# A change to a kernel

A Trainium2 kernel in raw Bass. Each change is traced through the code before it is run; then its result is given, and at the end why.

## The inputs

From the reference program:

~~~python
D_MODEL = 1024
BATCH = 1
SEQ = 256
DEPTH = 1
DEC_BATCH = 8
DEC_SEQ = 1
PAST_LEN = 2048
PAGE_SIZE = 128
CONV_DIM = D_MODEL
CONV_W = 3
HEAD_DIM = 64
N_HEADS = D_MODEL // HEAD_DIM
N_KV = max(N_HEADS // 8, 1)
GROUP = N_HEADS // N_KV
WINDOW = 128
ATTN_BLOCK = 128
ATTN_SCALE = HEAD_DIM ** -0.5
N_BUCKETS = 32
MAX_DISTANCE = 128
NEG_INF = -1e30
N_EXPERTS = 32
TOP_K = 4
D_EXPERT = D_MODEL
SWIGLU_ALPHA = 1.702
SWIGLU_LIMIT = 7.0
MOE_BLOCK = 128
EPS = 1e-5
IN_SPLITS = (CONV_DIM, CONV_DIM, CONV_DIM, N_HEADS * HEAD_DIM, N_KV * HEAD_DIM, N_KV * HEAD_DIM, D_MODEL, D_MODEL)
IN_DIM = sum(IN_SPLITS)
kernel_name = 'hybrid_shortconv_swa_moe_step'
_drawn_inputs = setup_inputs
def setup_inputs(seed: int = 0) -> dict:
    key = jax.random.key(seed)
    ks = jax.random.split(key, 24)
    def nrm(k, shape, s):
        return jax.random.normal(k, shape, jnp.float32) * s
    win_buf = min(WINDOW, PAST_LEN)
    return {
        'x_prompt': nrm(ks[0], (BATCH, SEQ, D_MODEL), 1.0),
        'x_sample': nrm(ks[1], (DEC_BATCH, DEC_SEQ, D_MODEL), 1.0),
        'state_conv': nrm(ks[2], (DEPTH, DEC_BATCH, CONV_W - 1, CONV_DIM), 1.0),
        'cache_k_win': nrm(ks[3], (DEPTH, DEC_BATCH, win_buf, N_KV, HEAD_DIM), 1.0),
        'cache_v_win': nrm(ks[4], (DEPTH, DEC_BATCH, win_buf, N_KV, HEAD_DIM), 1.0),
        'rel_bias': nrm(ks[5], (N_BUCKETS, N_HEADS), 0.5),
        'attn_norm_w': 1.0 + nrm(ks[6], (DEPTH, D_MODEL), 0.01),
        'w_in': nrm(ks[7], (DEPTH, D_MODEL, IN_DIM), D_MODEL ** -0.5),
        'conv_w': nrm(ks[8], (DEPTH, CONV_W, CONV_DIM), CONV_W ** -0.5),
        'q_norm_w': 1.0 + nrm(ks[9], (DEPTH, HEAD_DIM), 0.01),
        'k_norm_w': 1.0 + nrm(ks[10], (DEPTH, HEAD_DIM), 0.01),
        'sinks': nrm(ks[11], (DEPTH, N_HEADS), 0.5),
        'w_out': nrm(ks[12], (DEPTH, D_MODEL, D_MODEL), D_MODEL ** -0.5),
        'ffn_norm_w': 1.0 + nrm(ks[13], (DEPTH, D_MODEL), 0.01),
        'w_router': nrm(ks[14], (DEPTH, D_MODEL, N_EXPERTS), D_MODEL ** -0.5),
        'b_router': nrm(ks[15], (DEPTH, N_EXPERTS), 0.01),
        'w_up': nrm(ks[16], (DEPTH, N_EXPERTS, D_MODEL, 2 * D_EXPERT), D_MODEL ** -0.5),
        'b_up': nrm(ks[17], (DEPTH, N_EXPERTS, 2 * D_EXPERT), 0.01),
        'w_down': nrm(ks[18], (DEPTH, N_EXPERTS, D_EXPERT, D_MODEL), D_EXPERT ** -0.5),
        'b_down': nrm(ks[19], (DEPTH, N_EXPERTS, D_MODEL), 0.01),
    }
def setup_inputs(seed=0):
    import zlib
    import numpy as np
    out = dict(_drawn_inputs(seed))
    spreads = {}
    factors = {'q_norm_w': 8.0,
     'k_norm_w': 4.485,
     'sinks': 41.36,
     'b_up': 8.0,
     'b_down': 8.0,
     'b_router': 2.928}
    for name, (base, spread) in spreads.items():
        noise = np.random.default_rng([zlib.crc32(name.encode()), seed]).standard_normal(out[name].shape)
        drawn = base * np.exp(spread * noise) if base else spread * noise
        out[name] = __import__('jax').numpy.asarray(drawn.astype(out[name].dtype))
    for name, factor in factors.items():
        out[name] = (out[name] * factor).astype(out[name].dtype)
    return out
~~~

## The kernel

This version passes the check below. Parts that the changes do not touch are left out, as marked.

~~~python
from contextlib import ExitStack
import numpy as np
import concourse.bass as bass
from concourse import mybir
from concourse.alu_op_type import AluOpType as ALU
F32 = mybir.dt.float32
BF16 = mybir.dt.bfloat16
I32 = mybir.dt.int32
ACT = mybir.ActivationFunctionType
AX = mybir.AxisListType
D = 1024
SEQ, DEC = 256, 8
NT = SEQ + DEC
KT = D // 128
# ... lines 15 to 18 left out
NE, TOPK = 32, 4
FF = 1024
EPS = 1e-5
NEG = -1e30
ALPHA, LIMIT = 1.702, 7.0
TOK = [(0, 128), (128, 128), (256, DEC)]
CAP = 64
PASSES = -(-NT // CAP)
PAIRS = NE // 2
SLOTS = 6
SLOT = 4096
W_IN_CHUNKS, W_OUT_CHUNKS = 13, 2
FIRST_CHUNKS = W_IN_CHUNKS + W_OUT_CHUNKS
# ... lines 32 to 55 stand in the diff
    p = np.arange(128)
    c[:, C_ID:C_ID + 128] = np.eye(128)
    c[:, C_BLK:C_BLK + 128] = (p[:, None] // HD) == (p[None, :] // HD)
    c[:, C_TRI:C_TRI + 128] = p[:, None] < p[None, :]
    c[:, C_ONE:C_ONE + 128] = 1.0
    c[:, C_IOTA:C_IOTA + CAP + 1] = np.arange(CAP + 1)
# ... lines 62 to 75 left out
    for c, (kind, half) in enumerate(groups):
# ... lines 77 to 83 left out
    after = {n: [] for n in range(len(TILES))}
# ... lines 85 to 120 left out
FILL, _n = {}, 0
for _s in STEPS + BRANCH + [("x_turn", n) for n in range(4)]:
    _n += FILLS_OF.get(_s[0], 1)
    FILL[_s] = _n
PRE_FILLS = _n
# ... lines 126 to 138 left out
    def __init__(self, sem, base=0):
        self.sem, self.n = sem, base
# ... lines 141 to 143 left out
def build(nc, x_prompt, x_sample, state_conv, cache_k, cache_v, rel_bias, attn_norm_w, w_in, conv_w, q_norm_w,
          k_norm_w, sinks, w_out, ffn_norm_w, w_router, b_router, w_up, b_up, w_down, b_down, consts,
          y_prompt, y_sample, conv_prompt, k_prompt, v_prompt, conv_sample, k_sample, v_sample):
    with ExitStack() as ctx:
        def sb(name, shape, dt=F32):
            return ctx.enter_context(nc.sbuf_tensor(name, shape, dt))
        def sem(name):
            return ctx.enter_context(nc.semaphore(name))
        ring = sb("ring", [128, SLOTS, SLOT])
        x = sb("x", [128, 3, D])
        hn = sb("hn", [128, 3, D])
        cst = sb("cst", [128, C_N])
# ... lines 156 to 176 left out
        class Area:
            def __init__(self, at):
                self.at = at
            def take(self, n):
                self.at += n
                assert self.at <= AREA
                return area[:, self.at - n:self.at]
# ... lines 184 to 202 left out
        xrow = conv_row
        xsT = hn[:, 2, :].rearrange("p (k s) -> p k s", k=KT)
        late = x[:, 2, :]
        xs_row = keys[96:96 + DEC, :]
        bias_up = keys.bitcast(BF16)
        BASE = 2 * KT * NT - SLOT
        at = [BASE + n * SLOT for n in range(4)]
        single = [area[:, at[2]:at[2] + SLOT], area[:, at[3]:at[3] + SLOT]]
        raw_up = area[:, at[3]:at[3] + 2 * FF]
        raw_down = area[:, at[3] + 2 * FF:at[3] + 3 * FF]
        two = Area(at[2])
# ... lines 214 to 223 stand in the diff
        lin = two.take(FF).rearrange("p (e f) -> p e f", e=2)
        sig = two.take(FF).rearrange("p (e f) -> p e f", e=2)
        hn_low = two.take(FF).bitcast(BF16).rearrange("p (m d) -> p m d", m=2)
        assert two.at == at[3] + SLOT
        bias_down = two.take(D // 2).bitcast(BF16)
        sel = two.take(64).bitcast(BF16).rearrange("p (e s) -> p e s", e=2)
# ... lines 230 to 233 left out
        def unit(u):
            if u < SLOTS // 2:
                return ring[:, 2 * u:2 * u + 2, :].rearrange("p a n -> p (a n)")
            return area[:, at[0]:at[0] + 2 * SLOT]
# ... lines 238 to 241 left out
        def first_place(j):
            if j in SINGLE:
                return single[SINGLE[j]]
            u, half = FIRST_PLACE[j] // 2, FIRST_PLACE[j] % 2
            return unit(u)[:, SLOT * half:SLOT * half + SLOT]
# ... lines 247 to 262 left out
        zeros = table.rearrange("p h s -> p (h s)")[:, 0:256].bitcast(BF16)
        rev_sb = prob.rearrange("p h s -> p (h s)")[0:NH, 0:3 * WIN]
        rev_down = prob.rearrange("p h s -> p (h s)")[0:NH, 3 * WIN:4 * WIN]
        ident = cst[:, C_ID:C_ID + 128]
# ... lines 267 to 272 stand in the diff
        vecs_loaded = sem("vecs_loaded")
        rb_loaded = sem("rb_loaded")
        fnorm_loaded = sem("fnorm_loaded")
        sink_loaded = sem("sink_loaded")
        ring_full = [sem(f"ring_full{s}") for s in range(SLOTS)]
        ring_free = sem("ring_free")
        first_loaded = [sem(f"first_loaded{j}") for j in range(2 * PAIR_CHUNKS)]
        unit_half = [sem(f"unit_half{u}") for u in range(UNITS_KEPT)]
        unit_full = [sem(f"unit_full{u}") for u in range(UNITS_KEPT)]
# ... lines 282 to 285 left out
        misc_free = sem("misc_free")
# ... lines 287 to 317 left out
        turned = sem("turned")
# ... lines 319 to 324 left out
        sig_used = sem("sig_used")
# ... lines 326 to 345 left out
        glu_ready = sem("glu_ready")
        sig_ready = sem("sig_ready")
        a_ready = sem("a_ready")
        aT_full = sem("aT_full")
        aT_ready = sem("aT_ready")
        down_done = sem("down_done")
# ... lines 352 to 357 left out
        y_low = sem("y_low")
        hn_high = sem("hn_high")
        hn_rest = sem("hn_rest")
# ... lines 361 to 366 stand in the diff
            return pB[:, n, 0:256] if n < 2 else pA[:, 512 * n:512 * n + 256]
        block = ctx.enter_context(nc.Block())
        def w_in_chunk(c):
# ... lines 370 to 382 left out
        def _(sp):
            sp.dma_start(x[:, 0, :], x_prompt[0, 0:128, :]).then_inc(x_loaded[0], 16)
            sp.dma_start(x[0:DEC, 2, :], x_sample.rearrange("b t d -> (b t) d")).then_inc(x_loaded[2], 16)
# ... lines 386 to 388 left out
            sp.dma_start(rb[:], rel_bias).then_inc(rb_loaded, 16)
            for c in range(FIRST_CHUNKS):
                if c >= SLOTS:
                    sp.wait_ge(ring_free, c - SLOTS + 1)
                if c < W_IN_CHUNKS:
                    parts = w_in_chunk(c)
                else:
# ... lines 396 to 398 left out
                    parts = [(dst[:, t:t + 4], wo[:, t:t + 4]) for t in (0, 4)]
                for dst, src in parts:
                    sp.dma_start(dst, src).then_inc(ring_full[place(c)], 16)
            up = w_up.rearrange("(i e) (q p r) n -> e q i p (r n)", e=2, p=128, r=ROWS)
            down = w_down.rearrange("(i e) (p r) n -> e i p (r n)", e=2, p=128)
            def rows_of(b, i):
                src = up[b // 2, b % 2, bass.ds(i, 1)] if b < UP_CHUNKS else down[b - UP_CHUNKS, bass.ds(i, 1)]
                return src.rearrange("a p n -> (a p) n")
            def whole(b, i, turn):
                u = UNIT[turn % UNITS_KEPT]
                sp.dma_start(unit(u), rows_of(b, i)).then_inc(unit_full[u], 16)
            def half(b, i, turn, h):
                u = UNIT[turn % UNITS_KEPT]
                f = slice(SLOT * h, SLOT * h + SLOT)
                sp.dma_start(unit(u)[:, f], rows_of(b, i)[:, f]).then_inc((unit_half, unit_full)[h][u], 16)
            def pair(pairs2, odd, i):
                for b in range(PAIR_CHUNKS):
                    turn = (ODD if odd else EVEN) + b
# ... lines 417 to 435 stand in the diff
                sp.dma_start(first_place(j), rows_of(j // 2, 0)[:, f]).then_inc(first_loaded[j], 16)
# ... lines 437 to 443 stand in the diff
            for b in range(PAIR_CHUNKS):
                turn = PAIR_CHUNKS + b
                freed = turn - UNITS_KEPT
                for h in range(2):
                    if freed < PAIR_CHUNKS:
                        sp.wait_ge(ring_free, PAIR1_FREED + 2 * freed + h + 1)
                    elif h == 0:
                        sp.wait_ge(ring_free, LOOP_FREED + freed + 1)
                    half(b, 2, turn, h)
            with sp.Fori(1, PAIRS // 2 - 1) as h:
                pair(h, 1, h * 2 + 1)
                pair(h + 1, 0, h * 2 + 2)
# ... lines 456 to 481 stand in the diff
                           state_conv.rearrange("b j d -> (b j) d")).then_inc(state_loaded, 16)
            pool.wait_ge(misc_free, FILL["bias_table", 0])
            pool.dma_start(rev_dram[:, :], rev_sb).then_inc(rev_stored, 16)
# ... lines 485 to 487 left out
            pool.dma_start(fnorm[:].rearrange("p (q r) -> p q r", r=ROWS),
                           ffn_norm_w.rearrange("(q p r) -> p q r", p=128, r=ROWS)).then_inc(fnorm_loaded, 16)
# ... lines 490 to 496 left out
            pool.wait_ge(misc_free, FILL["h_cols", 0])
# ... lines 498 to 503 left out
            pool.wait_ge(misc_free, FILL["v_rows", 0])
# ... lines 505 to 508 left out
            pool.wait_ge(misc_free, FILL["k_rows", 0])
# ... lines 510 to 513 left out
            pool.wait_ge(misc_free, FILL["conv_rows", 1])
            pool.dma_start(conv_prompt[0, 0], conv_row[0:2, :]).then_inc(stored, 16)
            pool.dma_start(conv_sample[0, :, 1, :], conv_row[2:2 + DEC, :]).then_inc(stored, 16)
            pool.wait_ge(misc_free, FILL["values", 3])
# ... lines 518 to 522 left out
        def _(act):
# ... lines 524 to 527 left out
            act.dma_start(cst[:], consts).then_inc(consts_loaded, 16)
# ... lines 529 to 535 left out
            nc.scalar.activation(hn[:, 1, :], x[:, 1, :], ACT.Copy, scale=stat[:, 9:10]).then_inc(h1_ready, 1)
# ... lines 537 to 548 left out
            for what, a in STEPS:
# ... lines 550 to 579 left out
                elif what == "turn":
# ... lines 581 to 584 left out
                    for b in range(blocks):
                        ins = nc.scalar.activation(probT[:, b].rearrange("p h q -> p (h q)"),
                                                   pA[:, b * 1024:(b + 1) * 1024], ACT.Copy)
                    ins.then_inc(probT_ready, 1)
                elif what == "split":
                    raw, parts = ((raw_up, bias_up), (raw_down, bias_down))[a % 2]
                    if a < 2:
# ... lines 592 to 594 left out
                        nc.scalar.activation(parts[0:96, :], raw[0:96], ACT.Copy).then_inc(bias_cast, 1)
                        continue
                    act.wait_ge(bias_left, a - 1)
                    for j in range(a // 2, 3):
                        rows_ = slice(32 * j, 32 * j + 32)
                        ins = nc.scalar.activation(parts[rows_, :], raw[rows_], ACT.Copy)
                    ins.then_inc(bias_cast, 1)
# ... lines 602 to 605 left out
            halves = norms = 0
            for what, a in BRANCH:
                if what == "out":
                    a, half = a
                    r = TOK[a][1]
                    for h in ((0, 1) if a == 2 else (half,)):
                        halves += 1
                        act.wait_ge(x_added, halves)
                        f = slice(512 * h, 512 * h + 512)
                        ins = nc.scalar.activation(hn[0:r, a, f], x[0:r, a, f], ACT.Square,
                                                   accum_out=stat[0:r, 2 * a + h:2 * a + h + 1])
                    if h == 1:
                        ins.then_inc(norm_sq, 1)
                elif what == "rms":
# ... lines 620 to 624 left out
                    nc.scalar.activation(hn[0:r, a, :], x[0:r, a, :], ACT.Copy,
                                         scale=stat[0:r, 12 + a:13 + a]).then_inc(hn_ready, 1)
# ... lines 627 to 631 left out
            for n in (1, 3):
                act.wait_ge(first_full, n + 1)
                f = slice(256 * n, 256 * n + 256)
                nc.scalar.activation(xrow[:, f], first_xs(n), ACT.Copy).then_inc(first_rows_act, 1)
            def hn_split(n):
# ... lines 637 to 639 left out
                    act.wait_ge(hn_parts, n)
                nc.scalar.activation(hn_two[:, 0], src, ACT.Copy).then_inc(hn_high, 1)
                act.wait_ge(hn_rest, n + 1)
                nc.scalar.activation(hn_two[:, 1], src, ACT.Copy).then_inc(hn_mid, 1)
# ... lines 644 to 664 stand in the diff
                nc.scalar.activation(y_pair[64:128, 0:512], pB[0:64, 1, :], ACT.Copy).then_inc(y_ready, 1)
                if kind in ("whole", "over"):
                    return
                act.wait_ge(gate_col_ready, g + 1)
                act.wait_ge(y_ready, g + 1)
                for h in range(2):
                    f = slice(512 * h, 512 * h + 512)
                    if h:
                        act.wait_ge(y_ready_dve, g + 1)
                    nc.scalar.activation(y_parts[:, 0, f], y_pair[:, f], ACT.Copy, scale=gate_col).then_inc(y_high, 1)
                for h in range(2):
# ... lines 676 to 682 stand in the diff
            pair(PAIRS - 1, "whole")
            act.wait_ge(flag_ready, 1)
            over = act.value_load(flag[0:1, 0:1], min_val=0, max_val=1)
            with act.If(over > 0):
# ... lines 687 to 690 left out
        def _(dve):
            V = nc.vector
            step = Count(dve_step)
            def link(ins):
                ins.then_inc(dve_step, 1)
                dve.wait_ge(dve_step, step.next())
# ... lines 697 to 712 left out
            V.tensor_scalar(stat[:, 4:6], stat[:, 0:2], 1.0 / D, EPS, ALU.mult, ALU.add).then_inc(norm_in, 1)
# ... lines 714 to 716 left out
            V.tensor_scalar(hn[:, 0, :], x[:, 0, :], stat[:, 8:9], None, ALU.mult).then_inc(h_ready, 1)
# ... lines 718 to 726 left out
            freed = 0
            for what, a in STEPS:
# ... lines 729 to 791 left out
                elif what == "qknorm":
# ... lines 793 to 795 left out
                    ins = V.scalar_tensor_tensor(out=dst, in0=dst, scalar=cols[:, w:w + 1], in1=rt[:],
                                                 op0=ALU.mult, op1=ALU.mult)
                    if a == 0:
                        link(ins)
                        ins = V.tensor_copy(kR[:], kT[:, 0:SEQ][:, ::-1])
# ... lines 801 to 825 left out
                elif what == "bias":
# ... lines 827 to 832 left out
                    for kv in range(NKV):
                        ins = V.scalar_tensor_tensor(
# ... lines 835 to 848 left out
                elif what == "norm":
# ... lines 850 to 853 left out
                    for h in range(8):
                        ins = V.tensor_scalar(prob[:, h, 0:keys], prob[:, h, 0:keys], stat[:, 40 + h:41 + h], None,
# ... lines 856 to 888 left out
                elif what == "split" and a < SPLITS - 2:
                    raw, parts = ((raw_up, bias_up), (raw_down, bias_down))[a % 2]
                    dve.wait_ge(bias_cast, a + 1)
                    for j in range(a // 2 + 1, 3):
                        rows_ = slice(32 * j, 32 * j + 32)
                        ins = V.tensor_tensor(raw[rows_], raw[rows_], parts[rows_, :], ALU.subtract)
# ... lines 895 to 900 left out
            for k in range(KT):
                ins = V.tensor_scalar(w_router_sb[:, k, :], w_router_sb[:, k, :],
# ... lines 903 to 912 left out
            for what, a in BRANCH:
                if what == "out":
                    a, half = a
                    r = TOK[a][1]
                    for h in ((0, 1) if a == 2 else (half,)):
# ... lines 918 to 927 left out
                        for j in range(4):
                            ins = V.tensor_tensor(xs, pB[32 * j:32 * j + DEC, h, :], xs, ALU.add)
# ... lines 930 to 957 left out
                elif what == "count":
# ... lines 959 to 965 left out
                    if a == 0:
# ... lines 967 to 969 left out
                        for j in range(3):
                            ins = V.tensor_scalar(s_pos[32 * j:32 * j + DEC, 0:NE], t32[0:DEC, 2, :], -1.0, None, ALU.add)
# ... lines 972 to 1005 left out
            for n in (0, 2):
                dve.wait_ge(first_full, n + 1)
                f = slice(256 * n, 256 * n + 256)
                V.tensor_copy(xrow[:, f], first_xs(n)).then_inc(first_rows, 1)
                if n == 0:
                    dve.wait_ge(fnorm_loaded, 16)
                for k in (n, n + 1):
                    V.tensor_tensor(xsT[:, 2 * k:2 * k + 2, :], misc_bank()[:, 0:256].rearrange("p (k s) -> p k s", k=2),
                                    fw[:, 2 * k:2 * k + 2, :], ALU.mult).then_inc(misc_free, 1)
# ... lines 1015 to 1039 left out
            def pair(g, i, kind):
# ... lines 1041 to 1043 left out
                def link(ins):
                    nonlocal n
                    n += 1
                    ins.then_inc(dve_step, 1)
                    dve.wait_ge(dve_step, LINKS * g + (step0 + n))
                def bank(k):
                    dve.wait_ge(misc_full, base + (k + 1))
# ... lines 1051 to 1064 stand in the diff
                                    .to_broadcast([128, 3, 2, CAP]), ALU.mult).then_inc(gpick_ready, 1)
                    dve.wait_ge(gpick_ready, g + 1)
                    picks(pick if kind == "first" else loop_pick, pos[:, :, bass.ds((g + 1) * 2, 2)]).then_inc(pick_ready, 1)
                    s_picks(s_pos[0:96, bass.ds((g + 1) * 2, 2)]).then_inc(s_pick_ready, 1)
                def add(k, m, h):
# ... lines 1070 to 1086 stand in the diff
                def y_split():
                    for h in range(2):
                        f = slice(512 * h, 512 * h + 512)
                        dve.wait_ge(y_high, 2 * g + (h + 1))
                        V.scalar_tensor_tensor(out=y_pair[:, f], in0=y_pair[:, f], scalar=gate_col, in1=y_parts[:, 0, f],
                                               op0=ALU.mult, op1=ALU.subtract).then_inc(y_rest, 1)
                    for h in range(2):
                        f = slice(512 * h, 512 * h + 512)
                        dve.wait_ge(y_mid, 2 * g + (h + 1))
                        V.tensor_tensor(y_parts[:, 2, f], y_pair[:, f], y_parts[:, 1, f], ALU.subtract).then_inc(y_low, 1)
                def hn_split(n):
                    m, h = HN_HALVES[n]
                    src = hn[:, m, 512 * h:512 * h + 512]
                    dve.wait_ge(hn_high, n + 1)
                    V.tensor_tensor(src, src, hn_two[:, 0], ALU.subtract).then_inc(hn_rest, 1)
                    dve.wait_ge(hn_mid, n + 1)
                    V.tensor_tensor(hn_part(m, 2, h), src, hn_two[:, 1], ALU.subtract).then_inc(hn_low_ready, 1)
# ... lines 1104 to 1109 stand in the diff
                        add(k, *OUTPUTS[k])
                    activate(0)
                    add_sample(4)
                    next_picks()
# ... lines 1114 to 1116 left out
                    if kind != "last":
                        gathered(0, bank(5)).then_inc(misc_free, 1)
                        activate(1)
                        select(i + 1)
                        gathered(1, bank(6)).then_inc(misc_free, 1)
                        pick_rows(7)
                        x_turned(0, bank(8)).then_inc(misc_free, 1)
                        y_last()
                        x_turned(1, bank(9)).then_inc(misc_free, 1)
# ... lines 1126 to 1135 left out
                elif kind == "first":
                    activate(0)
                    V.tensor_reduce(stat[:, 60:61], bank(0)[:, 0:NE], AX.X, ALU.max).then_inc(misc_free, 1)
                    dve.wait_ge(misc_free, base + 1)
                    V.tensor_scalar(flag_f32[:], stat[0:1, 60:61], float(CAP), None, ALU.is_gt).then_inc(total_over, 1)
# ... lines 1141 to 1145 left out
                    for half in range(2):
                        gathered(half, bank(1 + half)).then_inc(misc_free, 1)
                    pick_rows(3)
                    for half in range(2):
                        x_turned(half, bank(4 + half)).then_inc(misc_free, 1)
                    y_last()
                    y_split()
                else:
# ... lines 1154 to 1158 left out
                    for half in range(2):
                        gathered(half, bank(half)).then_inc(misc_free, 1)
                    gate_rows(2)
                    for half in range(2):
                        x_turned(half, bank(3 + half)).then_inc(misc_free, 1)
# ... lines 1164 to 1168 left out
            pair(0, 0, "first")
            pair(1, 1, "second")
            with dve.Fori(2, PAIRS - 1) as i:
                pair(i, i, "steady")
            pair(PAIRS - 1, PAIRS - 1, "last")
# ... lines 1174 to 1180 stand in the diff
                with dve.Fori(1, PASSES) as q:
                    with dve.Fori(0, PAIRS) as i:
                        pair(q * PAIRS + i, i, "over")
        @block.tensor
        def _(pe):
# ... lines 1186 to 1190 left out
            def matmul(out, w, m, start=True, stop=True):
                return pe.matmul(out, w, m, start=start, stop=stop, skip_group_check=True)
            def tr(out, src):
                return pe.transpose(out, src, ident[0:src.shape[0], 0:src.shape[0]])
# ... lines 1195 to 1207 left out
            for what, a in STEPS:
                if what == "vectors":
                    tr(misc_bank()[:, 0:V_N], rows[0:V_N, :]).then_inc(misc_full, 1)
                elif what == "bias_table":
                    pe.wait_ge(rb_loaded, 16)
                    matmul(misc_bank()[0:NH, 0:128], rb[:], cst[0:NBUCKET, C_BUCKET:C_BUCKET + 128]).then_inc(misc_full, 1)
# ... lines 1214 to 1217 left out
                elif what == "tile":
# ... lines 1219 to 1221 left out
                    if a == 0:
                        pe.wait_ge(misc_free, FILL["h_cols", 0])
# ... lines 1224 to 1456 left out
            def gather(b, half, freed=False, parts=True):
                f = slice(512 * half, 512 * half + 512)
                for m in range(2):
                    chosen = (loop_pick if parts else pick)[:, m].rearrange("p e s -> p (e s)")
                    for c in range(3 if parts else 1):
                        mm = matmul(b[:], chosen, hn_part(m, c, half) if parts else hn[:, m, f],
                                    start=(m == c == 0), stop=False)
                        if freed and m == c == 0:
                            mm.then_inc(ring_free, 1)
                matmul(b[:], s_pick[0:96].rearrange("p e s -> p (e s)"),
                       s_parts[0:96, f], start=False).then_inc(misc_full, 1)
            def x_turn(b, half, freed=False):
                for k in range(4 * half, 4 * half + 4):
                    o = 128 * (k % ROWS)
                    mm = tr(b[:, o:o + 128], xrow[:, 512 * half + k % ROWS:512 * half + 512:ROWS])
                    if freed and k == 4 * half:
                        mm.then_inc(ring_free, 1)
                mm.then_inc(misc_full, 1)
            pe.wait_ge(bias_cast, SPLITS)
            def pair(g, pairs2, odd, kind, halves=False, pair1=False):
                first, last = kind == "first", kind == "last"
                base = {"first": PRE_FILLS, "over": OVER_BASE + PAIR_FILLS * g}.get(kind, PAIR_BASE + PAIR_FILLS * g)
                parity = {"first": PRE_FILLS, "over": OVER_BASE}.get(kind, PAIR_BASE) % 2
                def bank(k):
                    pe.wait_ge(misc_free, base + (k - 1))
                    return pM[:, (parity + k) % 2, :]
# ... lines 1483 to 1489 stand in the diff
                    if (last or halves) and h == 0:
# ... lines 1491 to 1497 stand in the diff
                    return j in FIRST_PLACE if first else pair1 or j % 2 == 1
                def columns_of(w, a, n):
                    w = w.rearrange("p (g a c) -> p g a c", a=2, c=2 * ROWS)
# ... lines 1501 to 1504 left out
                def up(j, freed=False):
                    e = j // UP_CHUNKS
                    c = j % UP_CHUNKS
                    if first and e == 0:
                        if c == 1:
                            first_turn(2)
                            first_turn(3)
                        pe.wait_ge(misc_free, FILL["x_turn", c])
                    elif j in (0, 2):
                        pe.wait_ge(misc_free, base - 1 + j // 2)
                    w = loaded(j)
                    for k in (2 * c, 2 * c + 1):
                        row = w[:, 2048 * (k % 2):2048 * (k % 2) + 2048]
                        for n in range(2):
                            for a in range(2):
                                mm = matmul(up_out(e, a, n), xsT[:, k, 64 * e:64 * e + 64], columns_of(row, a, n),
# ... lines 1521 to 1526 stand in the diff
                        mm.then_inc(ring_free, 1)
                def biases(e):
                    if e == 0:
                        pe.wait_ge(sel_ready, g + 1)
                    if not first:
# ... lines 1532 to 1535 left out
                    for a in range(2):
                        matmul(pB[64 * a:64 * a + 64, e, :], sel[0:96, e, :], bias_down[0:96, 512 * a:512 * a + 512],
                               stop=False)
                def act_turn(e, freed=False):
# ... lines 1540 to 1559 stand in the diff
                        mm.then_inc(ring_free, 1)
                def gate_turn(b, freed=False):
                    pe.wait_ge(gpick_ready, g + 1)
                    for m, (t0, r) in enumerate(TOK):
                        mm = tr(b[:, t0:t0 + r], gpick[0:r, m].rearrange("p e s -> p (e s)"))
                        if freed and m == 0:
                            mm.then_inc(ring_free, 1)
                    mm.then_inc(misc_full, 1)
                def scatter(k):
# ... lines 1569 to 1572 left out
                    for c in range(3):
                        mm = matmul(b[0:r, :], pickT[:, t0:t0 + r], y_parts[:, c, 512 * h:512 * h + 512],
                                    start=(c == 0), stop=(c == 2))
                    mm.then_inc(misc_full, 1)
                def scatter_sample(b, freed=False, parts=True):
                    for c in range(3 if parts else 1):
# ... lines 1579 to 1588 stand in the diff
                def own_scatters(k):
                    for n, (m, h) in enumerate(OUTPUTS):
                        b = bank(k + n)
# ... lines 1592 to 1594 left out
                        matmul(b[0:r, :], gateT[:, t0:t0 + r], y_pair[:, 512 * h:512 * h + 512]).then_inc(misc_full, 1)
# ... lines 1596 to 1598 left out
                if kind in ("steady", "last"):
# ... lines 1600 to 1614 left out
                    if not last:
# ... lines 1616 to 1618 left out
                        gather(bank(5), 0)
                    up(7)
                    if not last:
                        if pair1:
                            pe.wait_ge(hn_parts, 4)
# ... lines 1624 to 1634 stand in the diff
                    else:
                        pe.wait_ge(misc_free, base + 6)
                        own_scatters(6)
                        scatter_sample(bank(10), freed=True, parts=False)
                elif first:
                    up(0)
                    biases(0)
                    for j in (1, 2, 3):
                        up(j)
                    assert fills.n == PRE_FILLS, fills.n
# ... lines 1645 to 1661 stand in the diff
                        x_turn(bank(4 + half), half)
                else:
                    up(0)
                    biases(0)
# ... lines 1666 to 1694 left out
            with pe.If(over > 0):
                pe.wait_ge(pick_ready, PAIRS + 1)
                pe.wait_ge(s_pick_ready, PAIRS + 1)
# ... lines 1698 to 1728 left out
~~~

## The check

Each version is built for the chip and then run in the instruction-level simulator with its race detector on. The run must end, and the outputs must be finite and agree with the reference within bounds. A version can fail by a data race, a semaphore race, a deadlock, NaN or inf, wrong values, a read of memory that it has not written, or a refusal by the build. The simulator fills memory that was never written with NaN and refuses most reads of bytes that still belong to an earlier tile.

## Change 1, to the kernel above

~~~diff
--- before.py
+++ after.py
@@ -32,24 +32,25 @@
 ROWS = 4
 UP_CHUNKS, DOWN_CHUNKS = 4, 2
 PAIR_CHUNKS = UP_CHUNKS + DOWN_CHUNKS
-SINGLE = {2: 1, 7: 0}
-FIRST_PLACE = {0: 0, 1: 1, 3: 2, 4: 3, 5: 4, 6: 5, 8: 6, 9: 7, 10: 0, 11: 1}
-FIRST_ORDER = [0, 7, 1, 3, 2, 4, 9, 5, 6, 8, 10, 11]
-FREED = {j: FIRST_CHUNKS + n + 1 for n, j in enumerate(FIRST_PLACE)}
+SINGLE = {10: 0, 11: 1}
+FIRST_PLACE = {0: 0, 1: 1, 2: 2, 3: 3, 4: 4, 5: 5, 6: 6, 7: 7, 8: 0, 9: 1}
+FIRST_ORDER = [0, 10, 1, 2, 11, 3, 7, 4, 5, 6, 8, 9]
+HALF_FREED = FIRST_CHUNKS + 1
+FREED = {j: HALF_FREED + n + 1 for n, j in enumerate(FIRST_PLACE)}
 UNIT = [1, 2, 3, 0]
 UNITS_KEPT = len(UNIT)
 ODD, EVEN = 0, -PAIR_CHUNKS
 assert 2 * PAIR_CHUNKS % UNITS_KEPT == 0
 PAIRS2_TURNS = 2 * PAIR_CHUNKS // UNITS_KEPT
 HALF_PAIRS = (1, 2)
-PAIR1_FREED = FIRST_CHUNKS + len(FIRST_PLACE)
+PAIR1_FREED = HALF_FREED + len(FIRST_PLACE)
 LOOP_FREED = PAIR1_FREED + 2 * PAIR_CHUNKS - PAIR_CHUNKS
 def place(c):
     return (c + 3) % SLOTS
 def filled(c):
     return 32 * sum(n % SLOTS == c % SLOTS for n in range(c + 1))
 XIN, BG, CG, QC, KC_, VC_, GC, GA = 0, 1024, 2048, 3072, 4096, 4224, 4352, 5376
-C_ID, C_BLK, C_TRI, C_ONE, C_IOTA, C_BUCKET, C_SEL, C_HEAD, C_N = 0, 128, 256, 384, 512, 577, 705, 739, 867
+C_ID, C_IOTA, C_SEL, C_BLK, C_TRI, C_ONE, C_BUCKET, C_HEAD, C_N = 0, 128, 193, 227, 355, 483, 611, 739, 867
 V_ANORM, V_FNORM, V_CONV, V_QN, V_KN, V_N = 0, 8, 16, 40, 41, 42
 def constants():
     c = np.zeros((128, C_N), np.float32)
@@ -214,10 +215,14 @@
         aT = two.take(512).rearrange("p (r s) -> p r s", r=ROWS)
         y_pair = two.take(D)
         y_parts = two.take(3 * D // 2).bitcast(BF16).rearrange("p (c d) -> p c d", c=3)
-        pickT = two.take(NT // 2).bitcast(BF16)
+        pickT = two.take((SEQ + 32) // 2).bitcast(BF16)
+        sample_out = two.take(D // 4)
         gate_col = two.take(1)
+        early_aT = cst[:, C_BLK:C_BLK + 512].rearrange("p (r s) -> p r s", r=ROWS)
+        early_glu, early_lin = xrow[:, 0:FF // 2], xrow[:, FF // 2:FF]
         hn_two = two.take(512).bitcast(BF16).rearrange("p (c d) -> p c d", c=2)
-        gateT = hn_two.rearrange("p c d -> p (c d)").bitcast(F32)[:, 0:NT]
+        gateT = hn_two.rearrange("p c d -> p (c d)").bitcast(F32)[:, 0:SEQ + 32]
+        last_aT = y_parts.rearrange("p c d -> p (c d)").bitcast(F32)[:, 0:512].rearrange("p (r s) -> p r s", r=ROWS)
         assert two.at <= at[3]
         two.at = at[3]
         glu = two.take(FF).rearrange("p (e f) -> p e f", e=2)
@@ -267,6 +272,7 @@
         pA = ctx.enter_context(nc.psum_tensor("pA", [128, 2048], F32))
         pB = ctx.enter_context(nc.psum_tensor("pB", [128, 2, 512], F32))
         pM = ctx.enter_context(nc.psum_tensor("pM", [128, 2, 512], F32))
+        early_sig = pM[:, (PRE_FILLS + 1) % 2, :]
         rev_dram = nc.dram_tensor("rev_scratch", (NH, 3 * WIN), F32, kind="Internal")
         x_loaded = [sem(f"x_loaded{m}") for m in range(3)]
         consts_loaded = sem("consts_loaded")
@@ -361,6 +367,7 @@
         hn_mid = sem("hn_mid")
         hn_low_ready = sem("hn_low_ready")
         hn_parts = sem("hn_parts")
+        last_piece = [sem("last_piece0"), sem("last_piece1")]
         stored = sem("stored")
         final_stored = sem("final_stored")
         def first_xs(n):
@@ -417,19 +424,25 @@
                     sp.wait_ge(ring_free, 2 * PAIR_CHUNKS * pairs2 + (LOOP_FREED + turn - UNITS_KEPT + 1))
                     whole(b, i, turn)
             for j in FIRST_ORDER:
-                if j == 7:
+                if j == 10:
                     sp.wait_ge(misc_free, FILL["values", 3])
                     sp.wait_ge(misc_free, FILL["conv_rows", 1])
                     sp.wait_ge(bias_loaded[0], 48)
                     sp.wait_ge(bias_loaded[1], 48)
-                elif j == 2:
+                elif j == 11:
                     sp.wait_ge(bias_cast, SPLITS)
+                elif j == 7:
+                    sp.wait_ge(sig_used, 2 * KT)
+                elif j == 6:
+                    sp.wait_ge(misc_free, FILL["logits", 1])
+                elif j == 8:
+                    for h in range(2):
+                        sp.wait_ge(ring_free, HALF_FREED + h)
+                        f = slice(SLOT // 2 * h, SLOT // 2 * h + SLOT // 2)
+                        sp.dma_start(first_place(j)[:, f], rows_of(j // 2, 0)[:, f]).then_inc(first_loaded[j], 16)
+                    continue
                 elif j == 9:
-                    sp.wait_ge(sig_used, 2 * KT)
-                elif j == 8:
-                    sp.wait_ge(misc_free, FILL["logits", 1])
-                elif j >= 10:
-                    sp.wait_ge(ring_free, FREED[j - 10])
+                    sp.wait_ge(ring_free, FREED[1])
                 else:
                     sp.wait_ge(ring_free, max(c for c in range(FIRST_CHUNKS) if place(c) == FIRST_PLACE[j]) + 1)
                 f = slice(SLOT * (j % 2), SLOT * (j % 2) + SLOT)
@@ -437,7 +450,7 @@
             for b in range(PAIR_CHUNKS):
                 for h in range(2):
                     if b < UNITS_KEPT:
-                        sp.wait_ge(ring_free, FREED[((3, 4), (5, 6), (8, 9), (10, 11))[b][h]])
+                        sp.wait_ge(ring_free, FREED[2 + 2 * b + h])
                     else:
                         sp.wait_ge(ring_free, PAIR1_FREED + 2 * (b - UNITS_KEPT) + h + 1)
                     half(b, 1, b, h)
@@ -456,26 +469,34 @@
             for b in range(PAIR_CHUNKS):
                 turn = 2 * PAIR_CHUNKS * (PAIRS // 2 - 1) + ODD + b
                 sp.wait_ge(ring_free, LOOP_FREED + turn - UNITS_KEPT + 1)
-                for h in range(2):
-                    half(b, PAIRS - 1, turn, h)
+                half(b, PAIRS - 1, turn, 0)
+                if b < PAIR_CHUNKS - 1:
+                    half(b, PAIRS - 1, turn, 1)
+            u = UNIT[turn % UNITS_KEPT]
+            for (a, c), signal in zip(((4, 6), (6, 7), (7, 8)), (last_piece[0], last_piece[1], unit_full[u])):
+                f = slice(D * a, D * c)
+                sp.dma_start(unit(u)[:, f], rows_of(PAIR_CHUNKS - 1, PAIRS - 1)[:, f]).then_inc(signal, 16)
             def store(fills):
                 for k, (m, h) in enumerate(OUTPUTS):
                     f = slice(512 * h, 512 * h + 512)
                     sp.wait_ge(misc_free, fills + k + 1)
                     sp.dma_start(y_prompt[0, 128 * m:128 * m + 128, f], x[:, m, f]).then_inc(final_stored, 16)
                 sp.wait_ge(misc_free, fills + len(OUTPUTS) + 1)
-                sp.dma_start(y_sample.rearrange("b t d -> (b t) d"), xs_row).then_inc(final_stored, 16)
+                for q in range(4):
+                    f = slice(256 * q, 256 * q + 256)
+                    sp.dma_start(y_sample.rearrange("b t d -> (b t) d")[:, f],
+                                 sample_out[32 * q:32 * q + DEC, :]).then_inc(final_stored, 16)
             store(MAIN_FILLS - 5)
             sp.wait_ge(flag_ready, 1)
             over = sp.value_load(flag[0:1, 0:1], min_val=0, max_val=1)
-            sp.wait_ge(final_stored, 80)
+            sp.wait_ge(final_stored, 16 * 8)
             with sp.If(over > 0):
                 with sp.Fori(1, PASSES) as q:
                     with sp.Fori(0, PAIRS // 2) as h:
                         pair(q * (PAIRS // 2) + h, 0, h * 2)
                         pair(q * (PAIRS // 2) + h, 1, h * 2 + 1)
                 store(OVER_BASE + PAIR_FILLS * PAIRS * PASSES - 5)
-                sp.wait_ge(final_stored, 160)
+                sp.wait_ge(final_stored, 16 * 16)
         @block.gpsimd
         def _(pool):
             pool.dma_start(conv_row[0:2 * DEC, :],
@@ -644,21 +665,26 @@
                 act.wait_ge(hn_low_ready, n + 1)
                 nc.scalar.activation(src.bitcast(BF16), hn_two.rearrange("p c d -> p (c d)"), ACT.Copy).then_inc(hn_parts, 1)
             def pair(g, kind):
+                turned = (early_aT if kind == "first" else aT).rearrange("p r s -> p (r s)")
                 for e in range(2):
                     if kind == "second" and e == 0:
                         hn_split(0)
                         hn_split(1)
                     act.wait_ge(glu_ready, 2 * g + (e + 1))
-                    nc.scalar.activation(sig[:, e, :], glu[:, e, :], ACT.Sigmoid, scale=ALPHA).then_inc(sig_ready, 1)
+                    nc.scalar.activation(early_sig if kind == "first" else sig[:, e, :],
+                                         early_glu if kind == "first" else glu[:, e, :],
+                                         ACT.Sigmoid, scale=ALPHA).then_inc(sig_ready, 1)
                     if e == 0:
                         if kind == "second":
                             hn_split(2)
                             hn_split(3)
                         act.wait_ge(aT_full, 2 * g + 1)
-                        nc.scalar.activation(aT.rearrange("p r s -> p (r s)"), pA[:, 0:512], ACT.Copy).then_inc(aT_ready, 1)
+                        nc.scalar.activation(turned, pA[:, 0:512], ACT.Copy).then_inc(aT_ready, 1)
                 act.wait_ge(aT_full, 2 * g + 2)
-                nc.scalar.activation(aT.rearrange("p r s -> p (r s)"), pA[:, 1024:1536], ACT.Copy).then_inc(aT_ready, 1)
-                act.wait_ge(down_done, 2 * g + 1)
+                if kind == "whole":
+                    turned = last_aT.rearrange("p r s -> p (r s)")
+                nc.scalar.activation(turned, pA[:, 1024:1536], ACT.Copy).then_inc(aT_ready, 1)
+                act.wait_ge(down_done, 2 * g + (2 if kind == "first" else 1))
                 nc.scalar.activation(y_pair[0:64, 0:512], pB[0:64, 0, :], ACT.Copy)
                 nc.scalar.activation(y_pair[0:64, 512:1024], pB[64:128, 0, :], ACT.Copy)
                 act.wait_ge(down_done, 2 * g + 2)
@@ -676,7 +702,7 @@
                     f = slice(512 * h, 512 * h + 512)
                     act.wait_ge(y_rest, 2 * g + (h + 1))
                     nc.scalar.activation(y_parts[:, 1, f], y_pair[:, f], ACT.Copy).then_inc(y_mid, 1)
-            pair(0, "steady")
+            pair(0, "first")
             pair(1, "second")
             with act.Fori(2, PAIRS - 1) as i:
                 pair(i, "steady")
@@ -1051,14 +1077,16 @@
                     return pM[:, (parity + k) % 2, :]
                 u = pA[:].rearrange("p (e f two) -> p two e f", e=2, two=2)
                 def activate(e):
+                    gl, li, si = glu[:, e, :], lin[:, e, :], sig[:, e, :]
+                    if kind == "first":
+                        gl, li, si = early_glu, early_lin, early_sig
                     dve.wait_ge(up_done, 2 * g + (e + 1))
-                    V.tensor_scalar(glu[:, e, :], u[:, 0, e], LIMIT, None, ALU.min).then_inc(glu_ready, 1)
-                    link(V.tensor_scalar(lin[:, e, :], u[:, 1, e], -LIMIT, LIMIT, ALU.max, ALU.min))
+                    V.tensor_scalar(gl, u[:, 0, e], LIMIT, None, ALU.min).then_inc(glu_ready, 1)
+                    link(V.tensor_scalar(li, u[:, 1, e], -LIMIT, LIMIT, ALU.max, ALU.min))
                     dve.wait_ge(glu_ready, 2 * g + (e + 1))
-                    link(V.scalar_tensor_tensor(out=lin[:, e, :], in0=lin[:, e, :], scalar=1.0, in1=glu[:, e, :],
-                                                op0=ALU.add, op1=ALU.mult))
+                    link(V.scalar_tensor_tensor(out=li, in0=li, scalar=1.0, in1=gl, op0=ALU.add, op1=ALU.mult))
                     dve.wait_ge(sig_ready, 2 * g + (e + 1))
-                    V.tensor_tensor(lin[:, e, :], lin[:, e, :], sig[:, e, :], ALU.mult).then_inc(a_ready, 1)
+                    V.tensor_tensor(li, li, si, ALU.mult).then_inc(a_ready, 1)
                 def next_picks():
                     dve.wait_ge(pick_ready, g + 1)
                     V.tensor_tensor(gpick, pick if kind in ("first", "second") else loop_pick, gate[:, :, bass.ds(i * 2, 2)].unsqueeze(3)
@@ -1070,17 +1098,17 @@
                     xo = x[:, m, 512 * h:512 * h + 512]
                     V.tensor_tensor(xo, bank(k), xo, ALU.add).then_inc(misc_free, 1)
                 def add_sample(k):
-                    b = bank(k)
-                    for q in range(4):
-                        xo = xs_row[:, 256 * q:256 * q + 256]
-                        ins = V.tensor_tensor(xo, b[32 * q:32 * q + DEC, 0:256], xo, ALU.add)
-                    ins.then_inc(misc_free, 1)
+                    V.tensor_tensor(sample_out, bank(k)[:, 0:256], sample_out, ALU.add).then_inc(misc_free, 1)
                 def gate_rows(k):
-                    V.tensor_copy(gateT, bank(k)[:, 0:NT]).then_inc(misc_free, 1)
+                    if kind == "last":
+                        V.memset(gateT[:, NT:], 0.0)
+                    V.tensor_copy(gateT[:, 0:NT], bank(k)[:, 0:NT]).then_inc(misc_free, 1)
                 def pick_rows(k):
                     b = bank(k)[:, 0:NT]
+                    if kind == "first":
+                        V.memset(pickT[:, NT:], 0.0)
                     V.tensor_reduce(gate_col, b, AX.X, ALU.max).then_inc(gate_col_ready, 1)
-                    V.tensor_scalar(pickT, b, 0.0, None, ALU.is_gt).then_inc(misc_free, 1)
+                    V.tensor_scalar(pickT[:, 0:NT], b, 0.0, None, ALU.is_gt).then_inc(misc_free, 1)
                 def y_last():
                     dve.wait_ge(down_done, 2 * g + 2)
                     V.tensor_copy(y_pair[64:128, 512:1024], pB[64:128, 1, :]).then_inc(y_ready_dve, 1)
@@ -1104,6 +1132,8 @@
                 if kind in ("steady", "second", "last"):
                     dve.wait_ge(misc_free, base)
                     if kind == "second":
+                        for q in range(4):
+                            V.tensor_copy(sample_out[32 * q:32 * q + DEC, :], xs_row[:, 256 * q:256 * q + 256])
                         hn_split(0)
                         hn_split(1)
                     for k in range(4):
@@ -1174,7 +1204,7 @@
             dve.wait_ge(flag_ready, 1)
             over = dve.value_load(flag[0:1, 0:1], min_val=0, max_val=1)
             with dve.If(over > 0):
-                dve.wait_ge(final_stored, 80)
+                dve.wait_ge(final_stored, 16 * 8)
                 for k in range(REGATHER):
                     dve.wait_ge(misc_full, MAIN_FILLS + k + 1)
                     (gathered, x_turned)[k // 2](k % 2, pM[:, (MAIN_FILLS + k) % 2, :]).then_inc(misc_free, 1)
@@ -1483,7 +1513,7 @@
                 def loaded(j):
                     b, h = j // 2, j % 2
                     if first:
-                        pe.wait_ge(first_loaded[j], 16)
+                        pe.wait_ge(first_loaded[j], 32 if j == 8 else 16)
                         return first_place(j)
                     turn = (ODD if odd else EVEN) + b
                     u = UNIT[turn % UNITS_KEPT]
@@ -1491,7 +1521,7 @@
                         n = 1 + len(HALF_PAIRS) * PAIR_CHUNKS // UNITS_KEPT if last else 1
                         at_ = turn if last else PAIR_CHUNKS * (g - 1) + b
                         pe.wait_ge(unit_half[u], 16 * (n + at_ // UNITS_KEPT))
-                    elif last or halves or h == 0:
+                    elif not (last and j == 11) and (last or halves or h == 0):
                         pe.wait_ge(unit_full[u], 16 * PAIRS2_TURNS * pairs2 + 16 * (turn // UNITS_KEPT + 1))
                     return unit(u)[:, SLOT * h:SLOT * h + SLOT]
                 def frees(j):
@@ -1521,6 +1551,8 @@
                                             start=(k == 0), stop=(k == KT - 1))
                                 if freed and k == 2 * c and n == a == 0:
                                     mm.then_inc(ring_free, 1)
+                        if first and j == k == 0:
+                            mm.then_inc(ring_free, 1)
                     if c == UP_CHUNKS - 1:
                         mm.then_inc(up_done, 1)
                     elif frees(j):
@@ -1540,20 +1572,30 @@
                     pe.wait_ge(a_ready, 2 * g + (e + 1))
                     for r in range(ROWS):
                         o = 1024 * e + 128 * r
-                        mm = tr(pA[:, o:o + 128], lin[:, e, r:512:ROWS])
+                        mm = tr(pA[:, o:o + 128], (early_lin if first else lin[:, e, :])[:, r:512:ROWS])
                         if freed and r == 0:
                             mm.then_inc(ring_free, 1)
                     mm.then_inc(aT_full, 1)
-                def down(e, h):
+                def down(e, h, freed=False):
                     if h == 0:
                         pe.wait_ge(aT_ready, 2 * g + (e + 1))
                     j = 2 * UP_CHUNKS + 2 * e + h
                     w = loaded(j)
+                    rows_T = early_aT if first else last_aT if last and e == 1 else aT
                     for r in range(ROWS):
+                        if last and e == h == 1 and r < 3:
+                            if r != 1:
+                                pe.wait_ge(last_piece[r // 2], 16)
+                        elif last and e == h == 1:
+                            turn = ODD + j // 2
+                            pe.wait_ge(unit_full[UNIT[turn % UNITS_KEPT]],
+                                       16 * PAIRS2_TURNS * pairs2 + 16 * (turn // UNITS_KEPT + 1))
                         for a in range(2):
                             o = 1024 * r + 512 * a
-                            mm = matmul(pB[64 * a:64 * a + 64, e, :], aT[:, r, 64 * h:64 * h + 64], w[:, o:o + 512],
+                            mm = matmul(pB[64 * a:64 * a + 64, e, :], rows_T[:, r, 64 * h:64 * h + 64], w[:, o:o + 512],
                                         start=False, stop=(h == 1 and r == ROWS - 1))
+                            if freed and r == a == 0:
+                                mm.then_inc(ring_free, 1)
                     if h == 1:
                         mm.then_inc(down_done, 1)
                     elif frees(j):
@@ -1579,10 +1621,10 @@
                         for q in range(4):
                             f = slice(256 * q, 256 * q + 256)
                             if parts:
-                                mm = matmul(b[32 * q:32 * q + DEC, 0:256], pickT[:, SEQ:NT], y_parts[:, c, f],
+                                mm = matmul(b[32 * q:32 * q + 32, 0:256], pickT[:, SEQ:], y_parts[:, c, f],
                                             start=(c == 0), stop=(c == 2))
                             else:
-                                mm = matmul(b[32 * q:32 * q + DEC, 0:256], gateT[:, SEQ:NT], y_pair[:, f])
+                                mm = matmul(b[32 * q:32 * q + 32, 0:256], gateT[:, SEQ:], y_pair[:, f])
                             if freed and c == q == 0:
                                 mm.then_inc(ring_free, 1)
                     mm.then_inc(misc_full, 1)
@@ -1624,11 +1666,14 @@
                         gather(bank(6), 1, freed=True)
                     gate_turn(bank(5 if last else 7), freed=last)
                     down(0, 0)
-                    down(0, 1)
-                    act_turn(1, freed=True)
-                    if not last:
+                    if last:
+                        act_turn(1)
+                        down(0, 1)
+                    else:
+                        down(0, 1)
+                        act_turn(1, freed=True)
                         x_turn(bank(8), 0)
-                    down(1, 0)
+                    down(1, 0, freed=last)
                     down(1, 1)
                     if not last:
                         x_turn(bank(9), 1, freed=True)
@@ -1645,17 +1690,18 @@
                     totals(bank(0))
                     up(4, freed=True)
                     biases(1)
-                    for j in (5, 6, 7):
-                        up(j)
+                    up(5)
                     act_turn(0)
-                    down(0, 0)
+                    up(6)
+                    up(7)
+                    down(0, 0, freed=True)
                     down(0, 1)
                     act_turn(1, freed=True)
-                    down(1, 0)
                     next_gather_ready()
                     gather(bank(1), 0, parts=False)
+                    down(1, 0)
+                    gather(bank(2), 1, parts=False)
                     down(1, 1)
-                    gather(bank(2), 1, freed=True, parts=False)
                     gate_turn(bank(3))
                     pe.wait_ge(misc_free, base + 3)
                     for half in range(2):
~~~

### Trace

1. The diff in order.
 - Constants: down chunks 10 and 11 of the first pair go to `single`. Places 0..7, then 0 and 1, hold chunks 0..9. `HALF_FREED` adds one `ring_free` count. The `cst` columns are reordered.
 - Buffers: `pickT` grows to 288 columns. New names are `sample_out`, `early_aT` (in `cst`), `early_glu` and `early_lin` (in `xrow`), `last_aT` (in `y_parts`), `early_sig` (a `pM` bank) and `last_piece`.
 - SP: first-pair waits change, chunk 8 loads in two halves, the final chunk's second half in three pieces, and `y_sample` in four stores (counts 128 and 256).
 - ACT: early buffers for "first", `last_aT`, and a later `down_done` wait.
 - DVE: early buffers in `activate`, `add_sample` on 128 partitions, tail memsets, four copies in "second".
 - PE: half-free increment, moved turns, gathers and downs, 32-row sample scatters.

2. Area. From `at[2]`, in fp32 words: aT 512, y_pair 1536, y_parts 3072, pickT 3216, sample_out 3472, gate_col 3473, hn_two 3985. That is within 4096, so `assert two.at <= at[3]` holds. `gateT` needs 288 of 512 words.

3. Do the reordered constants overlap? ID 0–128, IOTA 65 columns to 193, SEL 34 to 227, BLK 355, TRI 483, ONE 611, BUCKET 739, HEAD 867. They do not. `early_aT` covers 227–739, so it destroys BLK, TRI, ONE and BUCKET. ACT writes it after `aT_full` 1, which follows `totals(bank(0))` and every earlier PE read, and follows DVE's `a_ready`. The bodies of `totals` and of the count steps are left out, but they sit before that point. Picks need IOTA, and transposes need ID; both stay outside.

4. Placement and SP waits. The old order 0,7,1,3,2,4,9,5,6,8,10,11 maps place for place to the new 0,10,1,2,11,3,7,4,5,6,8,9. The `values`/`bias_loaded` wait still guards `single[0]`, `bias_cast` still guards `single[1]`, `sig_used` place 7, and `logits` place 6. No wait went to another buffer.

5. `ring_free` in the first pair, counted from 15. up(0) after k=0 gives 16, and its end 17. up(1) gives 18, up(2) 19. up(4)'s first matmul gives 20 for chunk 3, and its end 21. up(5) gives 22, up(6) 23. `down(0, 0, freed=True)` gives 24 for chunk 7, its end 25 for chunk 8, and `act_turn(1, freed=True)` 26 for chunk 9. `PAIR1_FREED` is 16+10=26, which agrees. `FREED[j]` = 17+j agrees for each. Chunks 10 and 11 free nothing, and gather's old `freed=True` is gone. The Trainium skill's TensorE page states that MATMULs complete in program order, so the first matmul of the next block proves the previous reads.

6. Chunk 8. Columns 0:2048 of place 0 load at count 16, when row k=0 has been read; columns 2048:4096 load at 17. Both DMAs raise `first_loaded[8]`, and PE waits for 32, the full sum, so completion order is irrelevant. Pair 1: b=0 goes to unit 1 with FREED[2],[3], b=1 to unit 2 with 4,5, b=2 to unit 3 with 6,7, and b=3 to unit 0 with 8,9. Right places.

7. Chunk 10 now lives in `single[0]` until down(1,0). Who writes there earlier? aT is replaced by `early_aT`. `y_pair` is written after `down_done` 2 (the changed wait). `pick_rows(3)` calls `bank(3)` before its memset, and gate_turn follows down(1,1) on PE. `sample_out` and `hn_two` come in "second", after `y_last` and ACT's `down_done` wait. Chunk 11 covers glu, lin, sig and hn_low; "first" uses none of the first three, and `hn_low` is written in "second". Closed.

8. `early_lin` is single. Can activate(1) overwrite it under act_turn(0)? It waits for `up_done` 2, from up(7), issued after act_turn(0). `early_glu`: DVE has waited for `sig_ready` 1 before. Both lie in `xrow`: x_turn 2 and 3 read it inside up(1), before `up_done` 1. `gathered` rewrites it after gather(bank(1)), which follows act_turn(1).

9. `early_sig` is bank (PRE_FILLS+1)%2, which is bank(1), last used by x_turn 3. DVE drains that before `glu_ready` 1, which ACT awaits. `totals` uses the other bank. gather(bank(1)) waits only for an old `misc_free`; is the sigmoid still live? act_turn(1) ahead of it waits for `a_ready` 2, after DVE's multiply. The second sigmoid waits for `glu_ready` 2, behind up(7) and thus `a_ready` 1. The multiply has one PSUM input and fp32 data, so it is legal.

10. act_turn(0) amid the e=1 accumulation writes `pA[:, 0:512]`, while up(6) and up(7) go to `pA` columns from 1024. Separate banks, so the zero region cannot reach the sums.

11. First-pair `early_aT` rewrite for e=1 comes after `aT_full` 2, and act_turn(1) follows down(0,1). The gather between act_turn(1) and down(1,0) needs picks from DVE, whose printed waits ask for no later PE work; lines 1141–1145 are left out.

12. `sample_out` is copied only at partitions 32q..32q+7, yet `add_sample` reads all 128. Is the rest NaN? Chunk 10's DMA wrote all 128 partitions over words 0–4095 of that area, so the rest holds finite weights; they are never stored. The bank side: the matmuls write 32 rows per q, with zero pick columns 264–287, so all 128 rows are written. Copies to add: the hn_split exchange (`hn_rest`, then `hn_mid`) and the links of activate(0) lie between, so the dependent read is fenced.

13. Tail columns. `pickT` tail is zeroed in "first" and later writes touch 0:264. `gateT` tail is zeroed in "last" after hn_split's readers finished; "over" keeps it. The following DVE write carries `misc_free`, which PE awaits.

14. Last pair. act_turn(1) now precedes down(0,1), so ACT could overwrite aT; `last_aT` takes e=1 instead, and PE reads it under `last and e == 1`. The y_parts readers (`scatter`, `scatter_sample` on banks 0–4) precede gate_turn(bank(5)) on PE. The free moves to down(1,0)'s first matmul, after down(0,1): same count.

15. Pieces: words 4096–6144 for r=0,1, 6144–7168 for r=2, 7168–8192 for r=3. PE waits `last_piece[0]`, none, `last_piece[1]`, `unit_full`. SP turn 89 and PE turn 5 both give unit 2. `unit_full` still rises by 16 in total, so the over path's targets hold.

16. Stores: four `y_prompt` halves plus four sample quarters make 8×16=128, and both SP and DVE wait for it. The second round reaches 256.

17. No fault follows from the printed lines. The riskiest new access is PE's reuse of bank(1) after `early_sig`, closed by `pe.wait_ge(a_ready, 2 * g + (e + 1))` in act_turn(1). The remaining doubt is in unseen users of the overwritten constants. The forecast is a pass.

Verdict before the run: it passes the check (chance of passing: 85 in 100).

### Result

The version passed the check. It also gave the right result on a Trainium2 chip.

## Why change 1 passed

A near version failed with a data race:

~~~text
RaceCondition: Single-core race (core 0)
WRITE(ring) without proper synchronization with prior op READ(ring) which is PE instruction #877, but this WRITE is only synchronized with PE instructions through #876. The current op is SDMA packets on HWDGE queue of SP (qSPDynamicHW) engines 0,1,2,3,4,5,6,7,8,9,10,11,12,13,14,15 (#50 on engine 0).
Prior Instruction I-3144 :  PE Matmult out=[dt.float32@pA_set+1024:[[2048, 64], [1, 512]]] in=[dt.float32@ring_set+18432:[[24576, 128], [16, 64], [1, 8]], dt.float32@hn_set+2240:[[3072, 128], [1, 64]]] start_tensor_calc=False stop_tensor_calc=False tile_size=(128, 64) tile_position=(0, 0) 
[cut]
~~~

From that version to this one:

~~~diff
--- before.py
+++ after.py
@@ -1552,5 +1552,5 @@
                                 if freed and k == 2 * c and n == a == 0:
                                     mm.then_inc(ring_free, 1)
-                        if first and k == 0:
+                        if first and j == k == 0:
                             mm.then_inc(ring_free, 1)
                     if c == UP_CHUNKS - 1:
~~~

The near version broke the `ring_free` count. The new half-chunk increment must happen once. In `up`, `k` takes the value 0 only when `c` is 0, so for j=0 and j=4. `if first and j == k == 0:` lets only j=0 add it.

Counts then run 15, 16 (half of chunk 0), 17, 18, 19, 20 (up(4)'s first matmul, freeing chunk 3) and 21 at up(4)'s end, which is `FREED[4]` = 16+4+1. SP waits for that before pair 1's b=1, h=0 load into unit 2, the ring slot at 16384.

The near version had `if first and k == 0:`. There up(4) adds 21 on the last matmul of its k=0 row, before its second row is read. The message agrees. The prior read at `ring_set+18432` is 16384+2048, the second row of place 4. `hn_set+2240` is 2048+128+64, so k=1, e=1. The write is synchronized only through #876, one matmul before #877. The message does not name the load; it is likely that b=1, h=0 half.

The rule comes from the code: a `ring_free` threshold proves a PE read only if the increment that reaches it is on the instruction that reads or on a later one of PE. The near version on a chip: not run.

The trace in hindsight. Step 5 decided it: it counted up(4) as 20 at its first matmul and 21 at its end, matching `FREED`, and step 6 used 16 and 17 for chunk 8's halves. It did not quote the `j == k == 0` guard that keeps up(4) from adding a third count. Steps 3, 11 and 14 rested partly on left-out lines (the body of `totals`, 1141 to 1145, 1600 to 1614), as did step 13's "over" remark. The pass settles for the simulator that no unseen user of the overwritten constants or of the picks broke this run.

To carry over. When an increment is added inside a loop body shared by several chunks, list every call that meets its condition and recount the semaphore up to each threshold a DMA refill waits for.
